# Expert phase: when the token slot table is built, relative to the first expert steps, on the tensor and vector engines

A Trainium2 kernel in raw Bass, reviewed for correctness before it was run.

## The reference

~~~python
import math
import jax, jax.numpy as jnp
from jax import lax
import numpy as np
D_MODEL = 1024
BATCH = 1
SEQ = 512
DEPTH = 1
HEAD_DIM = 64
HEADS_PER_GROUP = 4
DILATION_GROUPS = ((128, 1), (512, 4), (2048, 16))
N_GROUPS = len(DILATION_GROUPS)
N_ATTN_HEADS = N_GROUPS * HEADS_PER_GROUP
ATTN_WIDTH = N_ATTN_HEADS * HEAD_DIM
ATTN_OUT_WIDTH = HEADS_PER_GROUP * HEAD_DIM
QUERY_BLOCK = 128
CONV_WIDTH = D_MODEL // 2
CONV_KERNEL = 31
N_BRANCHES = 2
SPLIT_POINTS = (ATTN_WIDTH, 2 * ATTN_WIDTH, 3 * ATTN_WIDTH, 3 * ATTN_WIDTH + 2 * CONV_WIDTH)
IN_COLS = 3 * ATTN_WIDTH + 2 * CONV_WIDTH + N_BRANCHES * D_MODEL
N_BUCKETS = 32
MAX_DISTANCE = 2048
N_EXPERTS = 16
N_EXPERT_GROUPS = 4
EXPERTS_PER_GROUP = N_EXPERTS // N_EXPERT_GROUPS
TOP_K = 2
D_FF_EXPERT = D_MODEL
MOE_BLOCK = 128
ALPHA = (2 * DEPTH) ** 0.25
BETA = (8 * DEPTH) ** -0.25
LN_EPS = 1e-5
kernel_name = "hybrid_dilated_attn_conformer_grouped_moe_deepnorm"
def layer_norm(x, g, b):
    xf = x.astype(jnp.float32)
    mu = xf.mean(-1, keepdims=True)
    var = jnp.square(xf - mu).mean(-1, keepdims=True)
    y = (xf - mu) * lax.rsqrt(var + LN_EPS) * g.astype(jnp.float32) + b.astype(jnp.float32)
    return y.astype(x.dtype)
def t5_bucket(dist):
    max_exact = N_BUCKETS // 2
    n = jnp.maximum(dist, 0)
    nf = jnp.maximum(n, 1).astype(jnp.float32)
    large = max_exact + (jnp.log(nf / max_exact) / math.log(MAX_DISTANCE / max_exact)
                         * (N_BUCKETS - max_exact)).astype(jnp.int32)
    large = jnp.minimum(large, N_BUCKETS - 1)
    return jnp.where(n < max_exact, n, large)
def dilated_group_attention(q, k, v, rel_bias, window, dilation):
    B, S, H, dh = q.shape
    r = dilation
    L = S // r
    W = window // r
    bq = math.gcd(L, QUERY_BLOCK)
    nb = L // bq
    bk = bq + W
    qb = q.reshape(B, nb, bq, r, H, dh)
    pad = ((0, 0), (W, 0), (0, 0), (0, 0), (0, 0))
    kp = jnp.pad(k.reshape(B, L, r, H, dh), pad)
    vp = jnp.pad(v.reshape(B, L, r, H, dh), pad)
    kidx = jnp.arange(nb)[:, None] * bq + jnp.arange(bk)[None, :]
    kb = kp[:, kidx]
    vb = vp[:, kidx]
    qi = jnp.arange(bq)[:, None]
    kj = jnp.arange(bk)[None, :]
    dist = qi + W - kj
    key_pos = (jnp.arange(nb) * bq)[:, None, None] + kj[None] - W
    valid = (dist >= 0) & (dist <= W) & (key_pos >= 0)
    bias = jnp.moveaxis(rel_bias[t5_bucket(dist * r)], -1, 0)
    s = jnp.einsum('bnqchd,bnkchd->bnchqk', qb, kb).astype(jnp.float32) * (dh ** -0.5)
    s = s + bias.astype(jnp.float32)
    s = jnp.where(valid[None, :, None, None], s, -jnp.inf)
    m = s.max(-1, keepdims=True)
    p = jnp.exp(s - m)
    den = p.sum(-1)
    o = jnp.einsum('bnchqk,bnkchd->bnqchd', p / den[..., None], vb.astype(jnp.float32))
    o = o.reshape(B, S, H, dh)
    lse = m[..., 0] + jnp.log(den)
    lse = jnp.transpose(lse, (0, 1, 4, 2, 3)).reshape(B, S, H)
    return o, lse
def conformer_conv(u, conv_w, conv_b, ln_g, ln_b, w_out):
    a, gate = jnp.split(u, 2, axis=-1)
    h = a * jax.nn.sigmoid(gate)
    h = lax.conv_general_dilated(h, conv_w[:, None, :], window_strides=(1,),
                                 padding=[(CONV_KERNEL - 1, 0)],
                                 dimension_numbers=('NWC', 'WIO', 'NWC'),
                                 feature_group_count=CONV_WIDTH) + conv_b
    h = jax.nn.silu(layer_norm(h, ln_g, ln_b))
    return h @ w_out
def gated_mixer(x, w_in, rel_bias, conv_w, conv_b, conv_ln_g, conv_ln_b, w_attn_out, w_conv_out, w_o):
    B, S, _ = x.shape
    proj = x @ w_in
    q, k, v, u, g = jnp.split(proj, list(SPLIT_POINTS), axis=-1)
    q = q.reshape(B, S, N_ATTN_HEADS, HEAD_DIM)
    k = k.reshape(B, S, N_ATTN_HEADS, HEAD_DIM)
    v = v.reshape(B, S, N_ATTN_HEADS, HEAD_DIM)
    outs, lses = [], []
    for gi, (window, dilation) in enumerate(DILATION_GROUPS):
        hs = slice(gi * HEADS_PER_GROUP, (gi + 1) * HEADS_PER_GROUP)
        o, lse = dilated_group_attention(q[:, :, hs], k[:, :, hs], v[:, :, hs],
                                         rel_bias[:, hs], window, dilation)
        outs.append(o)
        lses.append(lse)
    mix_w = jax.nn.softmax(jnp.stack(lses), axis=0)
    attn = jnp.einsum('gbsh,gbshd->bshd', mix_w, jnp.stack(outs))
    attn = attn.reshape(B, S, ATTN_OUT_WIDTH).astype(x.dtype)
    attn_branch = attn @ w_attn_out
    conv_branch = conformer_conv(u, conv_w, conv_b, conv_ln_g, conv_ln_b, w_conv_out)
    gates = jax.nn.sigmoid(g.astype(jnp.float32)).astype(x.dtype).reshape(B, S, N_BRANCHES, D_MODEL)
    merged = gates[:, :, 0] * attn_branch + gates[:, :, 1] * conv_branch
    return merged @ w_o
def grouped_moe(x2d, router_w, w_gu, w_dn):
    N, D = x2d.shape
    probs = jax.nn.softmax((x2d @ router_w).astype(jnp.float32), axis=-1)
    grp = probs.reshape(N, N_EXPERT_GROUPS, EXPERTS_PER_GROUP)
    group_score = lax.top_k(grp, TOP_K)[0].sum(-1)
    g_sel = jnp.argmax(group_score, axis=-1)
    in_group = jnp.take_along_axis(grp, g_sel[:, None, None], axis=1)[:, 0]
    top_vals, top_local = lax.top_k(in_group, TOP_K)
    expert_idx = g_sel[:, None] * EXPERTS_PER_GROUP + top_local
    gate_w = top_vals / top_vals.sum(-1, keepdims=True)
    n_slots = N * TOP_K
    e_flat = expert_idx.reshape(-1).astype(jnp.int32)
    tok = jnp.arange(n_slots) // TOP_K
    counts = jnp.zeros((N_EXPERTS,), jnp.int32).at[e_flat].add(1)
    padded = (counts + MOE_BLOCK - 1) // MOE_BLOCK * MOE_BLOCK
    pad_end = jnp.cumsum(padded)
    pad_start = pad_end - padded
    cnt_start = jnp.cumsum(counts) - counts
    order = jnp.argsort(e_flat, stable=True)
    sorted_e = e_flat[order]
    rank = jnp.arange(n_slots) - cnt_start[sorted_e]
    dest = jnp.zeros((n_slots,), jnp.int32).at[order].set((pad_start[sorted_e] + rank).astype(jnp.int32))
    n_blocks = -(-(n_slots + N_EXPERTS * (MOE_BLOCK - 1)) // MOE_BLOCK)
    buf = jnp.zeros((n_blocks * MOE_BLOCK, D), x2d.dtype).at[dest].set(x2d[tok])
    block_e = jnp.minimum(jnp.searchsorted(pad_end, jnp.arange(n_blocks) * MOE_BLOCK, side='right'),
                          N_EXPERTS - 1)
    def expert_block(args):
        xb, e = args
        a, b = jnp.split(xb @ w_gu[e], 2, axis=-1)
        return (jax.nn.silu(a) * b) @ w_dn[e]
    y_buf = lax.map(expert_block, (buf.reshape(n_blocks, MOE_BLOCK, D), block_e)).reshape(-1, D)
    y_slots = y_buf[dest].reshape(N, TOP_K, D)
    return jnp.einsum('nk,nkd->nd', gate_w.astype(x2d.dtype), y_slots)
def setup_inputs(seed: int = 0) -> dict:
    key = jax.random.key(seed)
    ks = jax.random.split(key, 18)
    f32 = jnp.float32
    def nrm(k, shape, fan_in, scale=1.0):
        return jax.random.normal(k, shape, f32) * (scale * fan_in ** -0.5)
    def gain(k, shape):
        return 1.0 + 0.02 * jax.random.normal(k, shape, f32)
    def small(k, shape):
        return 0.02 * jax.random.normal(k, shape, f32)
    x = jax.random.normal(ks[0], (BATCH, SEQ, D_MODEL), f32)
    w_in = nrm(ks[1], (DEPTH, D_MODEL, IN_COLS), D_MODEL)
    w_in = w_in.at[..., 2 * ATTN_WIDTH:3 * ATTN_WIDTH].multiply(BETA)
    return {
        "x": x,
        "w_in": w_in,
        "w_attn_out": nrm(ks[2], (DEPTH, ATTN_OUT_WIDTH, D_MODEL), ATTN_OUT_WIDTH),
        "w_conv_out": nrm(ks[3], (DEPTH, CONV_WIDTH, D_MODEL), CONV_WIDTH),
        "w_o": nrm(ks[4], (DEPTH, D_MODEL, D_MODEL), D_MODEL, BETA),
        "conv_w": nrm(ks[5], (DEPTH, CONV_KERNEL, CONV_WIDTH), CONV_KERNEL),
        "conv_b": small(ks[6], (DEPTH, CONV_WIDTH)),
        "conv_ln_g": gain(ks[7], (DEPTH, CONV_WIDTH)),
        "conv_ln_b": small(ks[8], (DEPTH, CONV_WIDTH)),
        "ln_mix_g": gain(ks[9], (DEPTH, D_MODEL)),
        "ln_mix_b": small(ks[10], (DEPTH, D_MODEL)),
        "expert_w_gate_up": nrm(ks[11], (DEPTH, N_EXPERTS, D_MODEL, 2 * D_FF_EXPERT), D_MODEL, BETA),
        "expert_w_down": nrm(ks[12], (DEPTH, N_EXPERTS, D_FF_EXPERT, D_MODEL), D_FF_EXPERT, BETA),
        "ln_ffn_g": gain(ks[13], (DEPTH, D_MODEL)),
        "ln_ffn_b": small(ks[14], (DEPTH, D_MODEL)),
        "router_w": nrm(ks[15], (D_MODEL, N_EXPERTS), D_MODEL),
        "rel_bias": 0.5 * jax.random.normal(ks[16], (N_BUCKETS, N_ATTN_HEADS), f32),
    }
def reference(x, w_in, w_attn_out, w_conv_out, w_o, conv_w, conv_b, conv_ln_g, conv_ln_b,
              ln_mix_g, ln_mix_b, expert_w_gate_up, expert_w_down, ln_ffn_g, ln_ffn_b,
              router_w, rel_bias):
    B, S, D = x.shape
    for l in range(DEPTH):
        h = gated_mixer(x, w_in[l], rel_bias, conv_w[l], conv_b[l], conv_ln_g[l], conv_ln_b[l],
                        w_attn_out[l], w_conv_out[l], w_o[l])
        x = layer_norm(ALPHA * x + h, ln_mix_g[l], ln_mix_b[l])
        m = grouped_moe(x.reshape(B * S, D), router_w, expert_w_gate_up[l], expert_w_down[l])
        x = layer_norm(ALPHA * x + m.reshape(B, S, D), ln_ffn_g[l], ln_ffn_b[l])
    return x
_drawn_inputs = setup_inputs
def setup_inputs(seed=0):
    import zlib
    import numpy as np
    out = dict(_drawn_inputs(seed))
    spreads = {}
    factors = {'conv_b': 6.404,
     'conv_ln_g': 25.363,
     'conv_ln_b': 64.631,
     'ln_ffn_g': 20.876,
     'ln_ffn_b': 21.752,
     'rel_bias': 20.761,
     'ln_mix_b': 2.702,
     'w_attn_out': 3.86}
    for name, (base, spread) in spreads.items():
        noise = np.random.default_rng([zlib.crc32(name.encode()), seed]).standard_normal(out[name].shape)
        drawn = base * np.exp(spread * noise) if base else spread * noise
        out[name] = __import__('jax').numpy.asarray(drawn.astype(out[name].dtype))
    for name, factor in factors.items():
        out[name] = (out[name] * factor).astype(out[name].dtype)
    return out
~~~

## The kernel before

This version passed the check below.

Parts that the change does not touch are left out, as marked.

~~~python
from contextlib import ExitStack
import math
import numpy as np
import concourse.bass as bass
from concourse import mybir
F32 = mybir.dt.float32
F32R = mybir.dt.float32r
I32 = mybir.dt.int32
ALU = mybir.AluOpType
ACT = mybir.ActivationFunctionType
AX = mybir.AxisListType
P = 128
D = 1024
S = 512
NT = S // P
KT = D // P
HD = 64
NG = 3
DIL = (1, 4, 16)
HPG = 4
GW = HPG * HD
AW = NG * GW
CW = D // 2
CT = CW // P
TAPS = 31
NBUCKET = 32
MAXDIST = 2048
NE = 16
EG = 4
FF = D
ALPHA = 2.0 ** 0.25
EPS = 1e-5
NEG = -1.0e30
GTW = 384
CH = 2048
CC = CH // KT
RM, HM = 3, 2
RE = 16
AHEAD = 4
LATER = 2
EARLY = (5, 7, 26, 27, 28, 29)
GU, DN = 8, 4
TAB = 32
MAXOV = TAB - 1 - NE
HALF = P // 2
STRIP = 32
STACK = 32 + HPG
PIECES = ((0, 1), (1, 2), (2, 3), (3, 4), (4, 6), (6, 8))
SHARE = (2, 3, 1, 1, 1, 4, 2, 6, 1, 3, 3, 3, 3, 3, 2, 2)
WIDE = 7
ROUTER_OPS = 20
BY_PLACE = (0, 1, WIDE, 5, 9, 10, 11, 12, 13, 6, 14, 15, 2, 3, 4, 8)
FIXED = NE - 1
SECOND = TAB - 1
SKIP = 8 * S
STEPS = [(i, half) for i in range(FIXED) for half in ((None,) if SHARE[i] <= 3 else (0, 1))]
EXTRA = len(STEPS) - FIXED
# ... lines 58 to 65 left out
def banks_of(j):
    if not isinstance(j, int):
        return SHARE[FIXED]
    i, half = STEPS[j]
    return SHARE[i] if half is None else SHARE[i] // 2
def gate_bank(j):
    return 0 if isinstance(j, int) and j == 0 else 3
def gates(half):
    return GU if half is None else GU // 2
def downs(half):
    return DN if half is None else DN // 2
def chunk_places():
    gate, down, at = [], [], 0
# ... lines 79 to 87 left out
GATE_AT, DOWN_AT, STATIC = chunk_places()
LATER_AT = GATE_AT[2] + GU
SPLIT = {GATE_AT[j] + c for j, (_, half) in enumerate(STEPS) if half is not None for c in range(gates(half))}
LATE = STATIC - 12 * FIXED
LATE_SLOTS = [ring_slot(STATIC - RE + k) for k in range(12)]
REST_SLOTS = [ring_slot(STATIC - DN + k) for k in range(DN)]
PRESUM = 2
LATE_BANK = 5
# ... lines 96 to 108 left out
CHUNKS = mixer_chunks()
NM = len(CHUNKS)
U_STEPS = range(0, 8)
QKV_STEPS = range(8, 26)
PAIR_STEPS = range(18, 22)
PAIR = 9
G1_STEPS = range(26, 34)
G0_STEPS = range(34, 42)
CONV_STEPS = range(42, 50)
ATTN_STEPS = range(50, 58)
UNITS = NG * NT
UNIT_STEP = [14 + u if u < 4 else 20 + u - 4 if u < 8 else 26 + u - 8 for u in range(UNITS)]
STEP_UNIT = {s: u for u, s in enumerate(UNIT_STEP)}
# ... lines 122 to 146 left out
CONV_PLAN = conv_plan()
STEP_END = [s for s in range(58) if chunk_of_step(s)[2]]
def tokens(row, g, i):
    return row[..., i * P:(i + 1) * P] if g == 0 else row[..., i::4]
def build(nc, x, w_attn_out, w_conv_out, w_o, ln_mix_g, ln_mix_b, expert_w_gate_up, expert_w_down,
# ... lines 152 to 154 left out
    with ctx:
        base = (nc.sbuf_base + 63) // 64 * 64
        KB = 1024
        def at(name, shape, dt, kb):
            return nc.alloc_sbuf_tensor_at(name, shape, dt, offset=base + int(kb * KB)).ap()
        def sem(name):
            return ctx.enter_context(nc.semaphore(name))
# ... lines 162 to 189 left out
        RAW_KB = (184.5, 160, 168.5, 176.5, 152, 40, 48, 32, 0, 16, 56, 72, 64, 80, 8, 24)
# ... lines 191 to 290 left out
        ps = ctx.enter_context(nc.psum_tensor("ps", [P, 8, S], F32)).ap()
        x1n = nc.dram_tensor("x1n", [S, D], F32).ap()
        yd = nc.dram_tensor("yd", [2 * S, D], F32).ap()
        slotd = nc.dram_tensor("slotd", [P * TAB, 3], I32).ap()
        raw_in_m = [sem(f"raw_in_m{s}") for s in range(RM)]
        SHARED = {5: 1, 6: 2, 7: 0}
        raw_in = [raw_in_m[SHARED[s]] if s in SHARED else sem(f"raw_in{s}") for s in range(RE)]
        M_USES = [len(range(SHARED[s] or RM, NM, RM)) if s in SHARED else 0 for s in range(RE)]
# ... lines 299 to 334 left out
        pool_set, lnf_in = sem("pool_set"), sem("lnf_in")
        idv, sel_blk, idx_mm = (sem(n) for n in ("idv", "sel_blk", "idx_mm"))
        xe_in = [sem(f"xe_in{s}") for s in range(2)]
        xe_late, second, xe_T, xt_ready = (sem(n) for n in ("xe_late", "second", "xe_T", "xt_ready"))
# ... lines 339 to 380 left out
        SUM_BANK = (6, 4, 0, 2)
# ... lines 382 to 391 left out
        def _(sp):
# ... lines 393 to 396 left out
            def gate_source(e, half, c):
                if isinstance(e, int):
                    return wgu_v[e, c] if half is None else wgh_v[e, half, c]
                if half is None:
                    return wgu_v[bass.ds(e, 1)].rearrange("a c p n -> (a c) p n")[c]
                return wgh_v[bass.ds(e, 1)].rearrange("a h j p k c -> (a h) j p k c")[half][c]
# ... lines 403 to 508 left out
        def _(pool):
# ... lines 510 to 559 left out
            pool.wait_ge(x1n_out, 16 * NT)
            pool.wait_ge(idv, 4)
            fetch_rows(xe[1], gidx, x1n, xe_in[1])
            pool.wait_ge(idv, 7)
            gather(2)
            pool.dma_start(slotd.rearrange("(s i) c -> s (i c)", s=P), slots).then_inc(slots_in, 16)
# ... lines 566 to 601 left out
        def _(pe):
# ... lines 603 to 827 left out
            for place, (c, t) in enumerate(order):
                n = 24 + c
                h_, l_ = in_tiles(hi_m[n % HM], n), in_tiles(lo_m[n % HM], n)
                opens = c not in [o[0] for o in order[:place]]
                if opens:
                    pe.wait_ge(hi_ready, n + 1)
# ... lines 834 to 902 left out
            def transpose_rows(i, done):
                n = min(slots_of(i), P)
                if not (isinstance(done, int) and done == 0):
                    pe.wait_ge(hT_ready, done)
                if isinstance(i, int):
# ... lines 908 to 915 left out
                if isinstance(i, int) and i == WIDE:
                    pe.wait_ge(second, 16)
                    for k in range(KT):
                        mm = pe.transpose(ps[:, 5, k * HALF:(k + 1) * HALF], xe2[:, k * P:(k + 1) * P],
                                          ident[0:HALF, 0:HALF])
                mm.then_inc(xe_T, 1)
            def gate_chunk(i, c, w, xt, bank):
                cols = [part[:, q * 512:(q + 1) * 512] for part in w for q in range(4 // len(w))]
                cols = [cols[0], cols[2], cols[1], cols[3]]
                for g in range(strips_of(i)):
                    for s in range(4):
                        at_ = slice(s * STRIP, (s + 1) * STRIP)
                        mm = pe.matmul(ps[at_, bank + g], xt[:, c, g * STRIP:(g + 1) * STRIP],
                                       cols[s], start=(c == 0), stop=(c == GU - 1))
                mm.then_inc(chunk_used, 1)
            def half_gate_chunk(i, c, w, xt, bank):
                for k in (2 * c, 2 * c + 1):
                    for g in range(strips_of(i)):
                        for s in range(4):
                            at_ = slice(s * STRIP, (s + 1) * STRIP)
                            col = k % 2 * D + s * 256
                            mm = pe.matmul(ps[at_, bank + g // 2, g % 2 * 256:(g % 2 + 1) * 256],
                                           xt[:, k, g * STRIP:(g + 1) * STRIP], w[:, col:col + 256],
                                           start=(k == 0 and g % 2 == 0), stop=(k == KT - 1), skip_group_check=True)
                mm.then_inc(chunk_used, 1)
            def down_chunk(i, c, w, h):
                for g in range(strips_of(i)):
                    for k in range(2):
                        for o in range(2):
                            at_ = slice((2 * k + o) * STRIP, (2 * k + o + 1) * STRIP)
                            kk = 2 * c + k
                            mm = pe.matmul(ps[at_, g], h[:, g, kk % 4, kk // 4],
                                           w[k][:, o * 512:(o + 1) * 512],
                                           start=(c == 0), stop=(c == DN - 1))
                mm.then_inc(chunk_used, 1)
            def last_down_chunk(c, w, h):
                for k in (2 * c, 2 * c + 1):
                    for g in range(SHARE[FIXED]):
                        for s in range(4):
                            at_ = slice(s * STRIP, (s + 1) * STRIP)
                            col = k % 2 * D + s * 256
                            mm = pe.matmul(ps[at_, LATE_BANK, g * 256:(g + 1) * 256], h[:, g, k % 4, k // 4],
                                           w[:, col:col + 256], start=(k == 0 and g == 0), stop=(k == KT - 1),
                                           skip_group_check=True)
                mm.then_inc(chunk_used, 1)
            def half_down_chunk(i, half, c, w, h):
                for k in (2 * c, 2 * c + 1):
                    for g in range(strips_of(i)):
                        for s in range(4):
                            at_ = slice(s * STRIP, (s + 1) * STRIP)
                            col = k % 2 * D + s * 256
                            mm = pe.matmul(ps[at_, g // 2, g % 2 * 256:(g % 2 + 1) * 256],
                                           h[:, g // 2, g % 2 * 2 + k % 2, k // 2], w[:, col:col + 256],
                                           start=(half == 0 and k == 0 and g % 2 == 0), stop=(half == 1 and k == 3),
                                           skip_group_check=True)
                mm.then_inc(chunk_used, 1)
            def transpose_hidden(j, rows):
                pe.wait_ge(he_ready, j + 1)
                pe.wait_ge(xt_ready, rows)
                if not isinstance(j, int):
                    pe.sem_inc(steps_begun, 1)
                for g in range(banks_of(j)):
                    for b in range(4):
                        mm = pe.transpose(ps[:, 6 + g // 2, (g % 2 * 4 + b) * HALF:(g % 2 * 4 + b + 1) * HALF],
                                          strip[HALF:P, g, b * P:(b + 1) * P], ident[HALF:P, HALF:P])
                mm.then_inc(he_T, 1)
            def first_block():
                pick_rows()
                pe.wait_ge(sel_blk, NT + 1)
                lookup(0)
                for b in range(3):
                    turn_rows(b)
                    lookup(b + 1)
                for c in range(GU):
                    if c == 1:
                        turn_rows(3)
                    pe.wait_ge(row_sb, c + 5 if c else 4)
                    if c == EARLY[0]:
                        pe.wait_ge(gate_in[0], 32)
                        w = gate_1
                    elif c == EARLY[1]:
                        pe.wait_ge(gate_in[1], 16)
                        w = [gate_0]
                    else:
                        pe.wait_ge(raw_in[ring_slot(c)], landed(c))
                        w = [raw_e[ring_slot(c)]]
                    gate_chunk(0, c, w, rows_of(0), gate_bank(0))
                    if c == GU - 2:
                        pe.wait_ge(row_sb, KT + 4)
                        transpose_rows(1, 0)
                pe.wait_ge(sel_blk, NT + 2)
                for t in range(NT):
                    for k in range(2):
                        mm = pe.matmul(ps[:, 2, 0:3 * TAB], slot_sel[:, t, k],
                                       entries[:, t, k].rearrange("p i c -> p (i c)"),
                                       start=((t, k) == (0, 0)), stop=((t, k) == (NT - 1, 1)))
                mm.then_inc(idx_mm, 1)
            def gate_up(j, between=None, behind=None):
                i, half = STEPS[j]
                pe.wait_ge(xt_ready, i)
                if j > 1:
                    pe.wait_ge(he_ready, j)
                for c in range(gates(half)):
                    p = GATE_AT[j] + c
                    slot = ring_slot(p)
                    pe.wait_ge(raw_in[slot], landed(p))
                    if half is None:
                        gate_chunk(i, c, [raw_e[slot]], rows_of(i), gate_bank(j))
                    else:
                        half_gate_chunk(i, c, raw_e[slot], rows_of(i), gate_bank(j))
                    if between is not None and c == 1:
                        between()
                if behind is not None:
                    behind()
                if half != 0 and i + 1 < FIXED:
                    transpose_rows(i + 1, j)
            def first_down():
                pe.wait_ge(hT_ready, 1)
                for c in range(DN - LATER):
                    p = DOWN_AT[0] + c
                    w = raw_e[ring_slot(p)]
                    pe.wait_ge(raw_in[ring_slot(p)], landed(p))
                    down_chunk(0, c, [w[:, 0:D], w[:, D:]], hT[0])
            def rest_of_first_down():
                pe.wait_ge(ahead_in, 48)
                down_chunk(0, DN - LATER, [raw_0[:, 0:D], raw_0[:, D:]], hT[0])
                down_chunk(0, DN - 1, raw_1, hT[0])
            def down(j):
                i, half = STEPS[j]
                pe.wait_ge(hT_ready, j + 1)
                if i > 0 and half != 1:
                    pe.wait_ge(ye_ready, i)
                for c in range(downs(half)):
                    p = DOWN_AT[j] + c
                    slot = ring_slot(p)
                    if j == 1 and c < 2:
                        pe.wait_ge(down_in[c], 16 * (c + 1))
                        parts = down_1 if c else [down_0[:, 0:D], down_0[:, D:]]
                    else:
                        pe.wait_ge(raw_in[slot], landed(p))
                        parts = [raw_e[slot][:, 0:D], raw_e[slot][:, D:]]
                    if half is None:
                        down_chunk(i, c, parts, hT[j % 2])
                    else:
                        half_down_chunk(i, half, c, raw_e[slot], hT[j % 2])
                    if c == downs(half) - 2 and j + 2 < len(STEPS):
                        following, part = STEPS[j + 1]
                        transpose_hidden(j + 1, following if part == 0 else min(following + 1, FIXED - 1))
            USES = [M_USES[s] + sum(ring_slot(q) == s for q in range(STATIC)) for s in range(RE)]
            def late_gate_up(i):
                pe.wait_ge(xt_ready, i)
                pe.wait_ge(he_ready, i + EXTRA)
                for c in range(GU):
                    slot = LATE_SLOTS[DN + c]
                    pe.wait_ge(raw_in[slot], (i - FIXED + USES[slot] + 1) * 16)
                    gate_chunk(i, c, [raw_e[slot]], rows_of(i), gate_bank(i))
            def late_down_chunk(i, c):
                slot = LATE_SLOTS[c]
                pe.wait_ge(raw_in[slot], (i + 1 - FIXED + USES[slot] + 1) * 16)
                last_down_chunk(c, raw_e[slot], hT[0])
            def late_down(i):
                pe.wait_ge(hT_ready, i + EXTRA + 1)
                for c in range(DN):
                    late_down_chunk(i, c)
            first_block()
            gate_up(1, lambda: transpose_hidden(0, 1))
            first_down()
            gate_up(2, lambda: transpose_hidden(1, 2), rest_of_first_down)
            down(1)
            for j in range(3, len(STEPS)):
                gate_up(j)
                down(j - 1)
            pe.wait_ge(tables, 2)
            nblk = pe.value_load(eti[0:1, TAB:TAB + 1], min_val=0, max_val=MAXOV) + NE
            with pe.Fori(FIXED, nblk) as i:
                transpose_hidden(i - 1 + EXTRA, i - 1)
                transpose_rows(i, i + EXTRA)
                late_down(i - 1)
                late_gate_up(i)
                pe.wait_ge(ye_ready, i)
            def add_residual(t, halves=(0, 1)):
                for half in halves:
                    pe.matmul(ps[:, SUM_BANK[t] + half], ident, x1[:, t, half * 512:(half + 1) * 512],
                              start=True, stop=False)
            def add_rows(t, rows, stationary):
                for half in range(2):
                    pe.matmul(ps[:, SUM_BANK[t] + half], stationary, rows[:, half * 512:(half + 1) * 512],
                              start=False, stop=False)
            def add_last(t):
                for half in range(2):
                    at_ = slice(half * HALF, (half + 1) * HALF)
                    pe.matmul(ps[:, SUM_BANK[t] + half], last_pick[at_, t], ye_last[at_], start=False, stop=True
                              ).then_inc(sum_ready, 1)
            pe.wait_ge(residual, NT)
            add_residual(PRESUM)
            transpose_hidden(nblk - 1 + EXTRA, nblk - 1)
            add_residual(NT - 1)
            pe.wait_ge(hT_ready, nblk + EXTRA)
            for c in range(DN):
                late_down_chunk(nblk - 1, c)
            for t in range(NT):
                if t < PRESUM:
                    pe.wait_ge(presum, 2 * t + 2)
                    add_residual(t)
                    if t == 0:
                        pe.wait_ge(last_ready, 1)
                        pe.wait_ge(ye_ready, nblk)
                else:
                    pe.wait_ge(diag_ready, 1)
                    pe.wait_ge(token_in[t], 16)
                    add_rows(t, yt[t][:, 0], gate_diag[:, 0, t])
                    add_rows(t, yt[t][:, 1], gate_diag[:, 1, t])
                add_last(t)
        @block.scalar
        def _(act):
            def cut(n):
                act.wait_ge(raw_in_m[n % RM], 16 * (n // RM + (n % RM > 0)))
                if n == PAIR + HM:
                    act.wait_ge(pair_used, 2)
                elif HM <= n < 24 + HM:
                    act.wait_ge(proj_done, STEP_END[n - HM] + 1)
                elif n >= HM:
                    act.wait_ge(wo_used, n - HM - 23)
                act.activation(hi_m[n % HM], raw_m[n % RM], ACT.Copy).then_inc(hi_ready, 1)
            def deviation(t, wait, n, done):
                act.wait_ge(wait, n)
                act.activation(sd[:, t], mv[:, t, 1:2], ACT.Sqrt, bias=cst[:, 36:37]).then_inc(done, 1)
            act.wait_ge(pool_set, 1)
            act.activation(warm, ones[:, 0:1], ACT.Copy)
            for p, (k0, k1) in enumerate(PIECES):
                last = p == len(PIECES) - 1
                act.wait_ge(x_in[p], 16)
                act.activation(xh[:, k0:k1], xr[:, k0:k1], ACT.Copy).then_inc(xh_ready, 1)
                act.activation(in_tiles(hi_m[0], 0)[:, k0:k1], front_w[:, k0:k1], ACT.Copy
                               ).then_inc(hi_ready if last else front_hi, 1)
            def evacuate(s):
                act.wait_ge(proj_done, s + 1)
                if s in U_STEPS:
                    if s % 4 >= 2:
                        c = s // 4 * 2 + s % 4 - 2
                        if c >= 2:
                            act.wait_ge(glu_done, c - 1)
                        act.activation(glu[:, c % 2], ps[:, s], ACT.Sigmoid).then_inc(glu_sig, 1)
                elif s in (12, 13):
                    act.activation(vv[0][:, 2 * (s - 12):2 * (s - 12) + 2],
                                   ps[:, s % 2].rearrange("p (i c) -> p i c", i=2), ACT.Copy).then_inc(proj_evac, 1)
                elif s in PAIR_STEPS:
                    act.activation(vv[1][:, s - 18], ps[:, s % 2, 0:GW], ACT.Copy)
                    act.activation(vv[2][:, s - 18], ps[:, s % 2, GW:2 * GW], ACT.Copy).then_inc(proj_evac, 1)
                elif s in QKV_STEPS:
                    g = 0 if s < 12 else 1 if s < 18 else 2
                    r = s - (8, 14, 22)[g]
                    if g == 2 and r == 0:
                        act.wait_ge(att_s, NT)
                    act.activation(qk[:, g % 2, r // 2, r % 2], ps[:, s % 2], ACT.Copy,
                                   scale=HD ** -0.5 if r < 2 else 1.0).then_inc(proj_evac, 1)
                elif s in G1_STEPS:
                    act.activation(sg1[:, s - 26], ps[:, s % 2], ACT.Copy).then_inc(proj_evac, 1)
# ... lines 1174 to 1294 left out
            def silu(j, used):
                act.wait_ge(chunk_used, used)
                if not (isinstance(j, int) and j == 0):
                    act.wait_ge(he_T, j)
                n, bank = banks_of(j), gate_bank(j)
# ... lines 1300 to 1313 left out
            def output(i, used):
                n = strips_of(i)
                act.wait_ge(chunk_used, used)
                if not (isinstance(i, int) and i == 0):
                    act.wait_ge(ye_ready, i)
                if not isinstance(i, int):
                    act.wait_ge(ye_free, i - FIXED + 2)
                    for g in range(n):
# ... lines 1322 to 1383 left out
        def _(dve):
# ... lines 1385 to 1674 left out
            SQ = [P, NE, NE]
            key, place, cap, extra, start, end, pos, tmp = (ex[:, r] for r in range(8))
            inner = lambda v: v.unsqueeze(1).to_broadcast(SQ)
            outer = lambda v: v.unsqueeze(2).to_broadcast(SQ)
            sq, sq2 = wide[:, 0:NE], wide2[:, 0:NE]
            over_t = lambda v: v.unsqueeze(1).to_broadcast([P, NT, NE])
            total = etf[:, TAB:TAB + 1]
            def order_places():
# ... lines 1683 to 1703 left out
            def slot_addresses():
# ... lines 1705 to 1735 left out
                ins.then_inc(sel_blk, 1)
            def fill_slots():
                dve.wait_ge(chunk_used, EARLY[0] + 1)
                dve.memset(xe[0], 0.0).then_inc(idv, 1)
                dve.wait_ge(idx_mm, 2)
                link(dve.tensor_copy(table, ps[:, 2, 0:3 * TAB].rearrange("p (i c) -> p i c", c=3)))
                link(dve.tensor_scalar(holes, table[:, :, 0:2], 0.0, float(SKIP + 1), ALU.is_equal, ALU.mult))
                link(dve.scalar_tensor_tensor(table[:, :, 0:2], table[:, :, 0:2], -1.0, holes, ALU.add, ALU.add))
                by_block = slots.rearrange("p (i c) -> p i c", c=3)
                dve.tensor_copy(by_block[:, :, 0:2], table[:, :, 0:2]).then_inc(idv, 1)
                dve.tensor_copy(by_block.bitcast(F32)[:, :, 2:3], table[:, :, 2:3]).then_inc(idv, 1)
            def table_entries(first, n):
                at_ = iota[:, first:first + n].unsqueeze(2).to_broadcast([P, n, NE])
# ... lines 1749 to 1757 left out
                link(dve.tensor_tensor(sq, outer(ids16), inner(end), ALU.is_lt))
                link(dve.tensor_tensor(sq2, outer(ids16), inner(start), ALU.is_ge))
                link(dve.tensor_tensor(sq, sq, sq2, ALU.mult))
                link(dve.tensor_tensor(sq, sq, inner(ids16), ALU.mult))
                link(dve.tensor_reduce(tmp, sq, AX.X, ALU.add))
                link(dve.tensor_tensor(etf[:, FIXED:FIXED + NE], etf[:, FIXED:FIXED + NE], tmp, ALU.add))
                dve.tensor_copy(eti[:, FIXED:], etf[:, FIXED:]).then_inc(tables, 1)
            def select(i):
                n = (slots_of(0), P)[i]
                for t in range(NT):
                    ins = dve.tensor_scalar(pe_sel[:, i, t, 0:n], iota[:, 0:n], rank[:, t, i:i + 1],
                                            sel[:, t, i:i + 1], ALU.is_equal, ALU.mult)
                    if i == 0 or t == NT - 1:
                        ins.then_inc(sel_blk, 1)
            def indices():
                dve.wait_ge(idx_mm, 1)
                dve.tensor_copy(idf, ps[:, 4, 0:2]).then_inc(idv, 1)
                dve.wait_ge(idv, 1)
                dve.tensor_scalar(idz, idf, 0.0, 8192.0, ALU.is_equal, ALU.mult).then_inc(idv, 1)
                dve.wait_ge(idv, 2)
                dve.scalar_tensor_tensor(idf, idf, -1.0, idz, ALU.add, ALU.add).then_inc(idv, 1)
                dve.wait_ge(idv, 3)
                dve.tensor_copy(gidx, idf[:, 0:1]).then_inc(idv, 1)
            def two_banks(bank, parts=slice(0, P)):
                return ps[parts, bank:bank + 2].rearrange("p a c -> p (a c)")
            def multiply(j):
                n, bank = banks_of(j), gate_bank(j)
                dve.wait_ge(silu_done, j + 1)
                gate = by_tile(strip[HALF:P, 0:n])
                dve.tensor_tensor(gate, gate, by_row(ps[HALF:P, bank:bank + n]), ALU.mult).then_inc(he_ready, 1)
            def hidden(j):
                n = banks_of(j)
                dve.wait_ge(he_T, j + 1)
                dst = hT[j % 2] if isinstance(j, int) else hT[0]
                dve.tensor_copy(dst[:, 0:n].rearrange("p g b h c -> p (g b h c)"), two_banks(6)[:, 0:n * 256]
                                ).then_inc(hT_ready, 1)
            def output(i, used=None):
                n = strips_of(i)
                dst = ye[i % 2] if isinstance(i, int) else ye[0]
                if isinstance(i, int):
                    dve.wait_ge(yc_ready, i + 1)
                else:
                    dve.wait_ge(chunk_used, used)
                    dve.wait_ge(ye_free, i - FIXED + 2)
                if isinstance(i, int) and i >= 2:
                    dve.wait_ge(y_out[i % 2], i // 2 * 16)
                if not isinstance(i, int):
                    for g in range(n):
                        for o in range(2, 4):
                            if g == n - 1 and o == 3:
                                dve.wait_ge(yc_ready, i + 1)
                            ins = dve.tensor_copy(ye[0][g * STRIP:(g + 1) * STRIP, o * 256:(o + 1) * 256],
                                                  ps[o * STRIP:(o + 1) * STRIP, LATE_BANK, g * 256:(g + 1) * 256])
                elif n <= 3:
                    for g in range(n):
                        for o in range(2):
                            at_ = slice(o * STRIP, (o + 1) * STRIP)
                            ins = dve.tensor_tensor(dst[g * STRIP:(g + 1) * STRIP, o * 512:(o + 1) * 512],
                                                    ps[at_, g], strip[at_, g], ALU.add)
                else:
                    for g in range(n):
                        for o in range(2, 4):
                            ins = dve.tensor_copy(wide_rows(i, g, o),
                                                  ps[o * STRIP:(o + 1) * STRIP, g // 2, g % 2 * 256:(g % 2 + 1) * 256])
                ins.then_inc(ye_ready, 1)
            def gain():
                dve.wait_ge(ln_in, 16)
                for t in range(NT):
                    dve.tensor_tensor(x1[:, t], x1[:, t], lnm, ALU.mult).then_inc(ln1_gain, 1)
            def shift():
                dve.wait_ge(ln_in, 32)
                for t in range(NT):
                    dve.tensor_tensor(x1[:, t], x1[:, t], lnm, ALU.add).then_inc(x1_ready, 1)
                for t in range(NT):
                    dve.wait_ge(x1_ready, t + 1)
                    dve.tensor_scalar(x1[:, t], x1[:, t], ALPHA, None, ALU.mult).then_inc(residual, 1)
            def gate_diagonals():
                dve.wait_ge(x1_ready, NT)
                for k in range(2):
                    for t in range(PRESUM, NT):
                        ins = dve.tensor_scalar(gate_diag[:, k, t], ident, gwt[:, k, t:t + 1], None, ALU.mult)
                ins.then_inc(diag_ready, 1)
            select(0)
            select(1)
            order_places()
            fixed_table()
            indices()
            late_blocks()
            gate_weights()
            slot_addresses()
            fill_slots()
            multiply(0)
            hidden(0)
            late_table()
            dve.wait_ge(row_T, 1)
            dve.wait_ge(x1n_out, 16 * NT)
            for j in range(1, len(STEPS)):
                multiply(j)
                hidden(j)
                before, part = STEPS[j - 1]
                if part != 0:
                    output(before)
                if STEPS[j] == (WIDE + 3, None):
                    gain()
                elif STEPS[j] == (WIDE + 5, None):
                    shift()
                    gate_diagonals()
            dve.wait_ge(tables, 2)
            nblk = dve.value_load(eti[0:1, TAB:TAB + 1], min_val=0, max_val=MAXOV) + NE
            with dve.Fori(FIXED, nblk) as i:
                output(i - 1, i * 12 + LATE + DN)
                multiply(i + EXTRA)
                hidden(i + EXTRA)
            dve.wait_ge(last_in, 32)
            dve.wait_ge(yd_clear, 16 * 2 * NT)
            link(dve.tensor_copy(last_at[:, NT:NT + 1], last_slots[:, 0:1]))
            for t in range(NT):
                link(dve.tensor_scalar(last_at[:, t:t + 1], last_at[:, NT:NT + 1], float(-t * P), None, ALU.add))
            for t in range(NT):
                ins = dve.tensor_scalar(last_pick[:, t], iota, last_at[:, t:t + 1], last_slots.bitcast(F32)[:, 2:3],
                                        ALU.is_equal, ALU.mult)
            ins.then_inc(last_ready, 1)
            dve.wait_ge(residual, NT)
            for t in range(PRESUM):
                dve.wait_ge(token_in[t], 16)
                for k in range(2):
                    if k == 1:
                        dve.wait_ge(presum, 2 * t + 1)
                    dve.scalar_tensor_tensor(x1[:, t], yt[t][:, k], gwt[:, k, t:t + 1], x1[:, t], ALU.mult, ALU.add
                                             ).then_inc(presum, 1)
            dve.wait_ge(lnf_in, 32)
            for t in range(NT):
                for half in range(2):
                    dve.wait_ge(sum_ready, 2 * t + half + 1)
                    dve.bn_stats(stats[:, t, half], ps[:, SUM_BANK[t] + half]).then_inc(fv, 1)
                dve.wait_ge(fv, 3 * t + 2)
                dve.bn_aggr(mv[:, t], stats[:, t]).then_inc(fv, 1)
                dve.wait_ge(fv, 3 * t + 3)
                dve.scalar_tensor_tensor(ot[t], two_banks(SUM_BANK[t]), mv[:, t, 0:1], lnf[:, 0], ALU.subtract, ALU.mult
                                         ).then_inc(lgv, 1)
                inverse(t, fsd, frstd)
            scale(NT - 1, ot[NT - 1], lnf, lgv, frstd, fin_last)
def bucket(dist):
    exact = NBUCKET // 2
    if dist < exact:
        return dist
    v = np.log(np.float32(dist) / np.float32(exact)) / np.float32(math.log(MAXDIST / exact)) * np.float32(NBUCKET - exact)
    return min(exact + int(v), NBUCKET - 1)
def constants():
    sq = np.zeros((5, P, P), np.float32)
    sq[0] = np.eye(P)
    sq[1] = np.triu(np.ones((P, P)), 1)
    sq[2] = np.arange(P)
    sq[3, :, 0:16] = np.arange(16)
    tok = np.arange(NT)[None, :] * P + np.arange(P)[:, None]
    sq[3, :, 16:20] = tok + 1
    for place, at in enumerate(BY_PLACE):
        sq[3, :, 40 + place] = at
        sq[3, :, 96 + place] = slots_of(at)
    sq[3, :, 56:72] = 15 - np.arange(16)
    sq[3, :, 56:58] = (80000, 40000)
    for t in range(NT):
        for k in range(2):
            sq[3, :, 72 + 4 * t + 2 * k] = tok[:, t]
            sq[3, :, 73 + 4 * t + 2 * k] = 2 * tok[:, t] + k
    sq[3, :, 88:95] = HALF * np.arange(7)
    sq[3, :, 24:28] = np.arange(4)
    sq[3, :, 36] = EPS
    for s in range(4):
        sq[3, s * STRIP:s * STRIP + NE, 112:128] = np.eye(NE)
    for r in range(HPG):
        a, m = divmod(r, 2)
        sq[4, r * 2 + m, a * HD:(a + 1) * HD] = 1.0
    return sq
def bias_places():
    places = np.full((NG, GTW), NBUCKET)
    for g, dil in enumerate(DIL):
        for c in range(GTW):
            delta = 2 * P - 1 - c
            if g == 0:
                ok, dist = 0 <= delta <= P, delta
            elif g == 1:
                ok, dist = delta >= 0, delta * dil
            else:
# ... lines 1942 to 1966 left out
_INS = ["x", "w_attn_out", "w_conv_out", "w_o", "ln_mix_g", "ln_mix_b", "expert_w_gate_up", "expert_w_down",
        "ln_ffn_g", "ln_ffn_b", "router_w"]
def kernel(**inputs):
# ... lines 1970 to 1977 left out
    laid_out = [("c_square", constants()), ("ln_mix_columns", columns),
# ... lines 1979 to 1981 left out
                ("bias_tiles", bias_rows(inputs["rel_bias"]))]
    gate_up = np.asarray(inputs["expert_w_gate_up"]).reshape(1, NE, D, 2, 2, FF // 2).transpose(0, 1, 2, 4, 3, 5)
    arranged = {"expert_w_gate_up": gate_up.reshape(1, NE, D, 2 * FF)}
    for name, a in [(n, arranged.get(n, inputs[n])) for n in _INS] + laid_out:
        a = np.ascontiguousarray(a)
        arrays[f"in_{name}"] = a
        args.append(nc.dram_tensor(f"in_{name}", a.shape, mybir.dt.from_np(a.dtype), kind="ExternalInput").ap())
    args.append(nc.dram_tensor("out_0", (1, S, D), F32, kind="ExternalOutput").ap())
# ... lines 1990 to 1993 left out
~~~

## The change

The slot-table matmuls move out of `first_block` and run inside the gate phase of step 1, after its fourth chunk, so the tensor engine no longer stalls on the vector engine's slot addresses before starting expert step 1. The vector engine does the multiply and transpose copy of step 0 first and fills the slots afterwards. `gate_up` takes a dictionary from chunk number to callback, so both the hidden transpose and the slot table can be placed inside it. An explicit wait on `idv` keeps `late_table` behind the finished slots.

~~~diff
--- before.py
+++ after.py
@@ -1002,16 +1002,17 @@
                     gate_chunk(0, c, w, rows_of(0), gate_bank(0))
                     if c == GU - 2:
                         pe.wait_ge(row_sb, KT + 4)
                         transpose_rows(1, 0)
+            def slot_table():
                 pe.wait_ge(sel_blk, NT + 2)
                 for t in range(NT):
                     for k in range(2):
                         mm = pe.matmul(ps[:, 2, 0:3 * TAB], slot_sel[:, t, k],
                                        entries[:, t, k].rearrange("p i c -> p (i c)"),
                                        start=((t, k) == (0, 0)), stop=((t, k) == (NT - 1, 1)))
                 mm.then_inc(idx_mm, 1)
-            def gate_up(j, between=None, behind=None):
+            def gate_up(j, between={}, behind=None):
                 i, half = STEPS[j]
                 pe.wait_ge(xt_ready, i)
                 if j > 1:
                     pe.wait_ge(he_ready, j)
@@ -1022,10 +1023,10 @@
                     if half is None:
                         gate_chunk(i, c, [raw_e[slot]], rows_of(i), gate_bank(j))
                     else:
                         half_gate_chunk(i, c, raw_e[slot], rows_of(i), gate_bank(j))
-                    if between is not None and c == 1:
-                        between()
+                    if c in between:
+                        between[c]()
                 if behind is not None:
                     behind()
                 if half != 0 and i + 1 < FIXED:
                     transpose_rows(i + 1, j)
@@ -1077,11 +1078,11 @@
                 pe.wait_ge(hT_ready, i + EXTRA + 1)
                 for c in range(DN):
                     late_down_chunk(i, c)
             first_block()
-            gate_up(1, lambda: transpose_hidden(0, 1))
+            gate_up(1, {1: lambda: transpose_hidden(0, 1), 3: slot_table})
             first_down()
-            gate_up(2, lambda: transpose_hidden(1, 2), rest_of_first_down)
+            gate_up(2, {1: lambda: transpose_hidden(1, 2)}, rest_of_first_down)
             down(1)
             for j in range(3, len(STEPS)):
                 gate_up(j)
                 down(j - 1)
@@ -1844,11 +1845,12 @@
             indices()
             late_blocks()
             gate_weights()
             slot_addresses()
-            fill_slots()
             multiply(0)
             hidden(0)
+            fill_slots()
+            dve.wait_ge(idv, 7)
             late_table()
             dve.wait_ge(row_T, 1)
             dve.wait_ge(x1n_out, 16 * NT)
             for j in range(1, len(STEPS)):
~~~

## The check

The check is the build for the chip, then a run in the instruction-level simulator with its race detector on. The run must end, and the outputs must be finite and agree with the reference within bounds. The ways it can end:

A. it passes
B. a data race: two accesses to the same memory (SBUF, PSUM or DRAM) that nothing orders, a PSUM bank conflict among them
C. a semaphore race: a wait that different increments can meet, or an increment or clear that is not ordered with a wait and can change what the wait sees
D. deadlock or hang: instructions wait on each other for ever, whether the build finds the cycle, the simulator stops, or the run times out
E. NaN or inf turns up in an output or on the way
F. wrong values: finite, but they differ from the reference by more than the check allows
G. a read of memory that was never written or still holds another tile's data, or an access out of bounds
H. the build refuses the kernel: no space, an operand or instruction that the hardware rules do not allow, or a check of the builder such as low-precision accumulation
I. the chip stops the program with an error

## The review, before the run

**Deadlock, traced in order.**
- PE finishes `first_block` and enters `gate_up(1)`. After chunk 1, `transpose_hidden(0, 1)` waits `he_ready >= 1`, which comes from `multiply(0)`.
- DVE reaches `multiply(0)` straight after `slot_addresses()`, and needs only `silu_done`. Nothing shown makes that depend on the slot table.
- PE raises `he_T`, DVE runs `hidden(0)`, then `fill_slots` waits `idx_mm >= 2`.
- PE reaches chunk 3 and waits `sel_blk >= NT + 2`, which DVE raised before `multiply(0)`. `slot_table` then raises `idx_mm`.
- `transpose_rows(2, 1)` at the end of `gate_up(1)` needs `gather(2)`, which Pool holds behind `idv >= 7`. `fill_slots` supplies that after `slot_table`, which PE has already passed.
- The visible chain has no cycle. Leaving `fill_slots` before `multiply(0)` would have made one, so both halves of the move are needed.

**Semaphore counts.**
- `indices` raises `idv` to 4. `fill_slots` adds three (memset, two copies), giving 7. The new wait and Pool's wait both match.
- `sel_blk` is NT from `select(0)`, one from `select(1)` and one from `slot_addresses`.
- `idx_mm` still reaches 2, and only PE raises it.

**PSUM bank 2.**
- `slot_table` writes `ps[:, 2, 0:96]`. Step 0's gate and down use banks 0 and 1. Step 1's gate starts at bank 3 with `SHARE[1] = 3`, so it uses 3 to 5. `transpose_hidden(0)` uses bank 6.
- The open accumulation groups of step 1 are therefore in other banks, and the `start` in bank 2 does not disturb them.
- The next visible writer of bank 2 is `down(1)` with g = 2. It waits `hT_ready >= 2`, from `hidden(1)`, after `fill_slots` has read the bank.
- `hT_ready >= 1` no longer implies that `fill_slots` is done. `first_down`, which relies on it, touches only banks 0 and 1. `transpose_rows(2, 1)` is also ordered through `gather(2)` and `idv`.

**The PE wait that moved.**
- `pe.wait_ge(sel_blk, NT + 2)` used to stand before every write of `gate_up(1)`. One DVE read it covered is `indices` reading `ps[:, 4, 0:2]`, because step 1 writes bank 4.
- That read is still ordered. `gate_up(1)` waits `xt_ready >= 1`, whose rows come from the fetch into `xe[1]`, which Pool issues after `idv >= 4`. The bank 4 read is `idv`'s first increment.
- `late_blocks`, `gate_weights` and `slot_addresses` should work on SBUF values only, but most of their bodies are not shown.

**`late_table` after `fill_slots`.** The last two copies of `fill_slots` are not linked. Before, the handshake of step 0 separated them from `late_table`. Now `dve.wait_ge(idv, 7)` does it directly.

**`xe[0]`.** The memset still waits `chunk_used >= 6`, and `gather(2)` still follows `idv >= 7`.

**Lifetime of `slot_sel` and `entries`.**
- They must now survive through chunk 3 of step 1. New events in that window are `hidden(0)` writing `hT[0]`, and any DMA released by `chunk_used` 9 to 12.
- `strip` is no new risk: `silu(0)` waits for the first eight chunks and could already overlap the old slot table.
- Buffers sit at hand-picked offsets that are not shown. An alias with `hT[0]`, or with an early weight buffer released by those counts, would now race. Ordinary ring slots hold live weights by this time, so an alias there is unlikely.

This lifetime deserves the least trust. Next is a possible wait on `idx_mm` or `idv` in ACT before `silu(0)`, or in SP before chunks 8 to 11; either would close a cycle.

**Python and numerics.** The default `{}` is never mutated. Step 1 has `half` None and eight chunks, so keys 1 and 3 both fire, and step 2's key 1 fires. The arithmetic is unchanged.

Chances: A 0.75, B 0.11, C 0.02, D 0.05, E 0.01, F 0.03, G 0.02, H 0.01, I 0.00.

Forecast: A

## The result

The version passed the check. It also gave the right result on a Trainium2 chip.

## An earlier try

An earlier version of this change failed with a data race:

~~~text
RaceCondition: Single-core race (core 0)
WRITE(wide_121) without proper synchronization with prior op READ(table_119) which is DVE instruction #476, but this WRITE is only synchronized with DVE instructions through #475.
Prior Instruction I-8685 : DVE TensorCopy wait:S[rv]>=83 out=[dt.int32@slots_190_set:[[96, 128], [3, 32], [1, 2]]] in=[dt.float32@table_119_set:[[96, 128], [3, 32], [1, 2]]]  update:S[idv]++1
Current Instruction I-8687 : DVE TensorTensor out=[dt.float32@wide_121_set:[[512, 128], [1, 272]]] in=[dt.float32@scratch_179_set+96:[[320, 128], [0, 17], [1, 16]], dt.float32@iota_145_set+15:[[128, 128], [1, 17], [0, 16]]] op=AluOpType.is_equal  update:S[rv]++1
~~~

From that version to this one:

~~~diff
--- before.py
+++ after.py
@@ -1843,18 +1843,19 @@
             order_places()
             fixed_table()
             indices()
             late_blocks()
             gate_weights()
             slot_addresses()
             multiply(0)
             hidden(0)
             fill_slots()
+            dve.wait_ge(idv, 7)
             late_table()
             dve.wait_ge(row_T, 1)
             dve.wait_ge(x1n_out, 16 * NT)
             for j in range(1, len(STEPS)):
                 multiply(j)
                 hidden(j)
                 before, part = STEPS[j - 1]
                 if part != 0:
                     output(before)
~~~

## Which parts matter

Each of these was run through the same check:

- the change without its part at lines 1848 to 1851 (from `fill_slots()`) of the kernel before: deadlocked ("DeadlockException: Deadlock detected! / simulate(): machine quiescent with 17 timeline(s) still parked — deadlock: /   core 0 I-1593: parked on SemWait { wait: SyncWait { sync_type: semaphore, id: 220, ant_name: Some("idv"), wait_mode: sem_ge_imm, wait_value: Some(7), wait_reg: None }, receive_overhead_ns: 8 }")

## Why

**The move on both engines.** In PE order, `transpose_hidden(0, 1)` runs after chunk 1 of `gate_up(1)` and `slot_table` after chunk 3. In DVE order, the new version runs `multiply(0)`, `hidden(0)`, then `fill_slots()`.

PE's `pe.wait_ge(he_ready, j + 1)` is met by `multiply(0)`, which no longer stands behind the slot table. DVE's `dve.wait_ge(idx_mm, 2)` is met by `slot_table`, which waits only for `sel_blk`, raised in `slot_addresses()` before `multiply(0)`.

The run without the DVE part shows that the PE part needs the DVE part. There DVE has `fill_slots()` before `multiply(0)`, while PE still has `transpose_hidden(0, 1)` before `slot_table`. DVE waits for PE's `idx_mm`, and PE waits for DVE's `he_ready`. The reported wait for `idv` 7 matches Pool's `pool.wait_ge(idv, 7)`, the only such wait printed in that variant. It is downstream: `fill_slots` never finishes, so `idv` never reaches 7. The message does not name the engines of the cycle; that is read from the code.

**`fill_slots` before `late_table`.** The earlier try had the same order without `dve.wait_ge(idv, 7)`, and it raced. The prior instruction is the copy of `table[:, :, 0:2]` into `slots`. The write into `wide` has 17 entries of 16 and starts at `iota` column 15, which fits `table_entries` with `first` = 15 and `n` = 17. Since the detector pairs `READ(table_119)` with `WRITE(wide_121)`, the two tiles share bytes.

The last two copies of `fill_slots` are not wrapped in `link`; they only raise `idv`. The report says the write was ordered through DVE #475, one short of the copy at #476.

The kernel before had `multiply(0)` and `hidden(0)` in between. `multiply(0)` raises `he_ready`, PE answers with `he_T`, and `hidden(0)` waits for it. That round trip through PE came after the copies and ordered them. Moving `fill_slots` past it removed an ordering that no line stated.

The added wait counts exactly. `indices` takes `idv` to 4, and the memset and two copies take it to 7. A wait for 6 would have left the second copy, which also reads `table`, uncovered (not run).

**PSUM bank 2.** `slot_table` writes `ps[:, 2, 0:3 * TAB]`. Step 0 uses banks 0 and 1 (`SHARE[0]` = 2). Step 1's gate uses banks 3 to 5 (`SHARE[1]` = 3), and the hidden transpose uses bank 6. The Trainium skill's page "PSUM — Partial Sum Buffer" says an opening matmul clears the accumulate bits of its whole bank on the quadrants it writes, so sharing a bank with step 1's open groups would matter. They do not share one.

The next printed writer is `down(1)`, at g = 2. It waits `hT_ready >= 2`, from `hidden(1)`, which follows `fill_slots` and the `idv` wait.

Of the DVE's semaphores, `first_down` itself waits only for `hT_ready >= 1`, which is now raised before `fill_slots` reads bank 2. It is safe because it touches only banks 0 and 1. It also follows `transpose_rows(2, 1)` in PE order, whose rows should come from `gather(2)`, issued after `pool.wait_ge(idv, 7)`; the PE wait for those rows is in lines left out.

**Bank 4.** Step 1's gate writes it, and `indices` reads it. The old `sel_blk` wait ahead of `gate_up(1)` is gone. `pe.wait_ge(xt_ready, i)` covers it, since those rows come from `xe[1]`, fetched after `pool.wait_ge(idv, 4)`. Part of that chain lies in lines left out.

**Not settled.** The layout offsets are mostly left out. The safe lifetime of `slot_sel` and `entries` through chunk 3 therefore rests on the clean run, not on a printed line. No run shown here placed `slot_table` after another chunk of step 1.

## On a chip

The version also gave the right result on a Trainium2 chip. Nothing shown says how many chip runs or which expert routings that covers, and a missing order can stay hidden by timing in any one run. For ordering, the simulator's race detector is therefore the stronger evidence, though only for the inputs it ran.

## The review in hindsight

The forecast was right, and two steps decided it.

The first was tracing both engines in order. The review wrote that "Leaving `fill_slots` before `multiply(0)` would have made one, so both halves of the move are needed." The run without the DVE part deadlocked as the first half of that sentence says; the DVE part without the PE part was not run.

The second was seeing that "The last two copies of `fill_slots` are not linked. Before, the handshake of step 0 separated them from `late_table`." The earlier try raced at exactly that point. The review credited the right line, `dve.wait_ge(idv, 7)`, and counted `idv` to 7.

It did not say which memory made that ordering necessary. The overlap of `table` and `wide` comes from layout that is not printed, so this is no fault of the reading. Its least trusted place, the lifetime of `slot_sel` and `entries`, came out clean. The general suspicion of aliased buffers was sound: the earlier try failed on an alias, only between a different pair of tiles.

## What to carry to other kernels

When a block moves past a cross-engine handshake on its own engine, list what that handshake ordered by accident: unlinked reads and writes before it, and conflicting accesses to the same or overlapping bytes after it. Give each such pair an explicit wait that counts the last of the earlier accesses, as `dve.wait_ge(idv, 7)` does here. When a producer moves later on one engine, check that its consumer on the other engine does not stand ahead of something the producer's engine needs first. Then ask again, for each older wait, whether the count it tests still implies what it used to.
